# A change to a kernel

A Trainium2 kernel in raw Bass for eight cores. Each change is traced through the code before it is run; then its result is given, and at the end why.

## The inputs

From the reference program:

~~~python
D_MODEL = 1024
BATCH = 1
SEQ = 2048
DEPTH = 1
N_META = 16
GRID_W = 64
D_ATTN = D_MODEL // 2
N_HEADS = 8
N_KV_HEADS = 2
HEAD_DIM = D_ATTN // N_HEADS
KV_GROUP = N_HEADS // N_KV_HEADS
D_KV = N_KV_HEADS * HEAD_DIM
ROPE_AXIS_PAIRS = HEAD_DIM // 4
ROPE_THETA = 10000.0
Q_BLOCK = 128
D_POOL = D_MODEL // 2
POOL_WINDOWS = (2, 4, 8, 16)
N_POOL_GROUPS = len(POOL_WINDOWS)
POOL_GROUP = D_POOL // N_POOL_GROUPS
D_MIX = D_ATTN + D_POOL
D_IN = D_ATTN + 2 * D_KV + D_POOL
D_FF = -(-8 * D_MODEL // (3 * 256)) * 256
EPS = 1e-6
kernel_name = "hybrid_gqa_axialrope_multiscale_pool_swiglu"
_drawn_inputs = setup_inputs
def setup_inputs(seed: int = 0) -> dict:
    key = jax.random.key(seed)
    ks = jax.random.split(key, 14)
    f32 = jnp.float32
    def gain(k, shape):
        return 1.0 + 0.05 * jax.random.normal(k, shape, f32)
    return {
        "x": jax.random.normal(ks[0], (BATCH, SEQ, D_MODEL), f32),
        "meta_tokens": jax.random.normal(ks[1], (N_META, D_MODEL), f32),
        "norm_mix": gain(ks[2], (DEPTH, D_MODEL)),
        "w_in": jax.random.normal(ks[3], (DEPTH, D_MODEL, D_IN), f32) * D_MODEL ** -0.5,
        "q_norm": gain(ks[4], (DEPTH, HEAD_DIM)),
        "k_norm": gain(ks[5], (DEPTH, HEAD_DIM)),
        "attn_out_norm": gain(ks[6], (DEPTH, D_ATTN)),
        "w_pool": jax.random.normal(ks[7], (DEPTH, N_POOL_GROUPS, POOL_GROUP, POOL_GROUP), f32) * POOL_GROUP ** -0.5,
        "pool_scale": gain(ks[8], (DEPTH, D_POOL)),
        "w_out": jax.random.normal(ks[9], (DEPTH, D_MIX, D_MODEL), f32) * D_MIX ** -0.5,
        "norm_ffn": gain(ks[10], (DEPTH, D_MODEL)),
        "w_ffn_in": jax.random.normal(ks[11], (DEPTH, D_MODEL, 2 * D_FF), f32) * D_MODEL ** -0.5,
        "w_ffn_down": jax.random.normal(ks[12], (DEPTH, D_FF, D_MODEL), f32) * D_FF ** -0.5,
        "norm_final": gain(ks[13], (D_MODEL,)),
    }
def setup_inputs(seed=0):
    import zlib
    import numpy as np
    out = dict(_drawn_inputs(seed))
    spreads = {}
    factors = {}
    for name, (base, spread) in spreads.items():
        noise = np.random.default_rng([zlib.crc32(name.encode()), seed]).standard_normal(out[name].shape)
        drawn = base * np.exp(spread * noise) if base else spread * noise
        out[name] = __import__('jax').numpy.asarray(drawn.astype(out[name].dtype))
    for name, factor in factors.items():
        out[name] = (out[name] * factor).astype(out[name].dtype)
    return out
~~~

## The kernel

This version passes the check below. Parts that the changes do not touch are left out, as marked.

~~~python
# ... lines 1 to 4 stand in the diff
F32 = mybir.dt.float32
F32R = mybir.dt.float32r
ACT = mybir.ActivationFunctionType
ALU = mybir.AluOpType
AX = mybir.AxisListType
CORES = 8
P = 128
D = 1024
SEQ = 2048
META = 16
GRID_W = 64
HEADS, KV, HD = 8, 2, 64
HG = HEADS // KV
DA = HEADS * HD
DKV = KV * HD
DP = 512
GROUPS = 4
WINDOWS = (2, 4, 8, 16)
DFF = 2816
EPS = 1e-6
ROPE_THETA = 10000.0
L = META + SEQ
KT = D // P
OWN = SEQ // CORES
HALO = max(WINDOWS) // 2
EXT = META + 2 * HALO
XO = OWN + EXT
UW = OWN + 2 * HALO
CT = OWN // P
REST = CORES - 1
NT = SEQ // P
NKT = NT + 1
PAIRS = CORES + 1
FT = DFF // P
W_TILES = KT + 3 * FT
ROUNDED = 4
RAW = 8
def split_hi(act, hi, src, scale=1.0):
    return act.activation(hi, src, ACT.Copy, scale=scale)
# ... lines 44 to 49 left out
def project(nc, m, a, sem, sb):
    ident, ones, eps, ps = m.ident, m.ones, m.eps, m.ps
    X_RING, T_RING, W_RAW, W_RING, X_PAIRS, KV_RING = ROUNDED, 4, 8, 4, 4, 3
# ... lines 53 to 59 left out
    w_hi = [m.k_st[:, i // 2, SEQ // 2 + i % 2 * DA:SEQ // 2 + (i % 2 + 1) * DA] for i in range(W_RING)]
    w_lo = [m.v_lo[:, i // 2, 8 * (i % 2):8 * (i % 2) + 8].rearrange("p t n -> p (t n)") for i in range(W_RING)]
    o_room = m.o_sb[:].rearrange("p a n -> p (a n)")
    k_tok = o_room[:, 0:2 * CT * DKV].rearrange("p (s t g n) -> p s t g n", s=2, t=CT, g=KV)
    t2 = o_room[:, 2 * CT * DKV:3 * CT * DKV]
    x_hi = m.rounded[:].rearrange("p s (k n) -> p s k n", k=KT)
    x_tok = sb("x_tok", [P, T_RING, D])
    x_low = sb("x_lo", [P, X_RING, D], F32R)
    x_lo = x_low[:].rearrange("p s (k n) -> p s k n", k=KT)
    u_place = lambda x, k: x[:, (2 + k // 2) % X_RING, k % 2 * DP:(k % 2 + 1) * DP]
    wkv_hi = sb("wkv_hi", [P, KT, 2 * DKV], F32R)
    wkv_lo = sb("wkv_lo", [P, KT, 2 * DKV], F32R)
# ... lines 72 to 90 stand in the diff
    own_in = [sem(f"p_own_in{i}") for i in range(OWN_PARTS)]
    wkv_in = [sem(f"p_wkv_in{h}") for h in range(2)]
    x_in = [sem(f"p_x_in{j}") for j in range(X_PAIRS)]
# ... lines 94 to 100 left out
    u_used, u_copied, u_scaled = sem("p_u_used"), sem("p_u_copied"), sem("p_u_scaled")
    x_hi_done, x_lo_done = sem("p_x_hi_done"), sem("p_x_lo_done")
    ss_done, sd_done, rs_done = sem("p_ss_done"), sem("p_sd_done"), sem("p_rs_done")
# ... lines 104 to 117 stand in the diff
    def tiles(i):
        return (0, 1) if i == 0 else (NT,) if i == 1 else (CT * (i - 1), CT * (i - 1) + 1)
    def tiles_until(i):
        return sum(len(tiles(j)) for j in range(i + 1))
# ... lines 122 to 146 left out
        before, after = OWN + META, OWN + META + HALO
        return ((HALO, 0, OWN), (0, before, HALO), (HALO + OWN, after, HALO))
    def wait_u_low(eng, k):
        if k in U_POOL:
            eng.wait_ge(u_pool_lo, U_POOL.index(k) + 1)
        else:
            eng.wait_ge(u_lo_done, k + 1 - sum(c < k for c in U_POOL))
    def sync(sp):
        half = KT // 2
        def load_tokens(n):
            t, r = TILES[n], width(TILES[n])
            if n >= T_RING:
                sp.wait_ge(ss_done, n - T_RING + 1)
            sp.dma_start(x_tok[0:r, n % T_RING, :], a["x_tok"][t * P:t * P + r]).then_inc(tok_in[n % T_RING], 16)
        def load_x(c):
            if c in (2, 3):
                sp.wait_ge(w_lo_done, (c - 1) * W_RAW // 2)
            elif c >= X_PAIRS:
                sp.wait_ge(x_lo_done, CT * (c - X_PAIRS + 1))
            sp.dma_start(x_raw[:, slot_of(c)], a["x_rest"][c]).then_inc(x_in[slot_of(c)], 16)
        def load_u(h):
            sp.wait_ge(x_lo_done, CT * (4 + h))
            for k in range(half * h, half * (h + 1)):
                sp.dma_start(u_raw[:, k, :], a["w_qu"][KT + k]).then_inc(u_in[h], 16)
        sp.dma_start(g_in[:], a["norm_mix"]).then_inc(g_in_in, 16)
        for i, g in enumerate(("q_norm", "k_norm")):
            sp.dma_start(g_row[:, i * HD:(i + 1) * HD], a[g].unsqueeze(0)).then_inc(g_row_in, 16)
        for i in range(OWN_PARTS):
            sp.dma_start(part(m.x_own, i), part(a["x_own"], i)).then_inc(own_in[i], 16)
            for w in range(PART * i, PART * (i + 1)):
# ... lines 177 to 186 stand in the diff
        load_tokens(4)
        sp.dma_start(rope[:, FIRST + 1:], a["rope"][:, FIRST + 1:]).then_inc(rope_in[1], 16)
        for c in range(2, REST):
# ... lines 190 to 192 left out
        for n in range(2 * REST + 1, NKT):
# ... lines 194 to 196 left out
    def scalar(act, q_high, k_one_copy):
# ... lines 198 to 205 left out
        def split_u(k):
            act.wait_ge(u_in[2 * k // KT], 16 * KT // 2)
            act.wait_ge(kv_done, NKT - CT if k < KT // 2 else NKT)
            if k in U_POOL:
                act.wait_ge(u_gained, U_POOL.index(k) + 1)
                split_hi(act, u_place(m.rounded, k), u_raw[:, k, :]).then_inc(u_hi_done, 1)
            else:
                split_hi(act, u_place(m.rounded, k), u_raw[:, k, :], g_in[:, k:k + 1]).then_inc(u_hi_done, 1)
# ... lines 214 to 216 left out
        def split(t):
            c = x_pair(t)
            act.wait_ge(x_in[slot_of(c)], 16 * (c // X_PAIRS + 1))
            if t - X_RING >= CT:
                act.wait_ge(kv_done, TILES.index(t - X_RING) + 1)
            split_hi(act, hi_lo(t)[0], raw_tile(t)).then_inc(x_hi_done, 1)
        def square(n):
            r, x = width(TILES[n]), x_tok[:, n % T_RING, :]
            act.wait_ge(tok_in[n % T_RING], 16 * (n // T_RING + 1))
            act.activation(x[0:r], x[0:r], ACT.Square, accum_out=ss[0:r, n:n + 1]).then_inc(ss_done, 1)
        def deviations(i):
            n0, n1, r = tiles_until(i) - len(tiles(i)), tiles_until(i), width(tiles(i)[0])
            act.wait_ge(ss_done, n1)
            act.activation(sd[0:r, n0:n1], ss[0:r, n0:n1], ACT.Sqrt, scale=1.0 / D, bias=eps[0:r]).then_inc(sd_done, 1)
        def key_square(i):
            n, r = len(tiles(i)), rows(i)
# ... lines 233 to 244 stand in the diff
            split_hi(act, m.k_st[0:HD, :, keys(i)],
# ... lines 246 to 258 stand in the diff
            split_own(i)
            for w in range(PART * i, PART * (i + 1)):
# ... lines 261 to 283 stand in the diff
        for i in range(3, PAIRS):
# ... lines 285 to 292 stand in the diff
            square(2 * i - 1)
            head_norm(i - 1)
            if i == PAIRS - 1:
                split_u(2)
                split_u(3)
            square(2 * i)
# ... lines 299 to 305 stand in the diff
        key_hi(PAIRS - 3)
        split_u(4)
        split_u(5)
        head_norm(PAIRS - 1)
        split_u(6)
        split_u(7)
        key_hi(PAIRS - 2)
        k_one_copy(0)
        key_hi(PAIRS - 1)
        k_one_copy(1)
        act.wait_ge(u_used, KT)
        for u0, c0, n in u_segments():
            act.copy(m.u_sb[:, :, u0:u0 + n], ps[:, U:U + GROUPS, c0:c0 + n]).then_inc(u_copied, 1)
    def vector(dve, chunk_maximum, tail_maximum):
        steps = [0]
        def link(ins):
            steps[0] += 1
            ins.then_inc(dve_step, 1)
            dve.wait_ge(dve_step, steps[0])
        def split_own(i):
            dve.wait_ge(xo_hi_done, i + 1)
            dve.tensor_tensor(part(xo_lo, i), part(m.x_own, i), part(xo_hi, i).bitcast(F32), ALU.subtract).then_inc(xo_lo_done, 1)
        def split_w(w):
            dve.wait_ge(w_hi_done, w + 1)
            dve.scalar_tensor_tensor(w_lo[w % W_RING], w_raw[:, w, :], g_in[:, w:w + 1], w_hi[w % W_RING].bitcast(F32),
                                     ALU.mult, ALU.subtract).then_inc(w_lo_done, 1)
        def split_u(k):
            dve.wait_ge(u_hi_done, k + 1)
            dve.scalar_tensor_tensor(u_place(x_low, k), u_raw[:, k, :], g_in[:, k:k + 1], u_place(m.rounded, k).bitcast(F32),
                                     ALU.mult, ALU.subtract).then_inc(u_lo_done, 1)
        def split_kv(k):
            dve.wait_ge(wkv_hi_done, k + 1)
            dve.scalar_tensor_tensor(wkv_lo[:, k, :], wkv_raw[:, k, :], g_in[:, k:k + 1], wkv_hi[:, k, :].bitcast(F32),
                                     ALU.mult, ALU.subtract).then_inc(wkv_lo_done, 1)
# ... lines 340 to 346 stand in the diff
            g = g_qk[:, which, :]
            dve.tensor_tensor(out[:, :, 0:HD], table[:, :, 0:HD], g.unsqueeze(1).broadcast_to([P, n, HD]), ALU.mult)
            halves = lambda x: x.rearrange("p t (b n) -> p t b n", b=2)
            turned = g.rearrange("p (b n) -> p b n", b=2)[:, ::-1, :].unsqueeze(1).broadcast_to([P, n, 2, HD // 2])
            link(dve.tensor_tensor(halves(out[:, :, HD:]), halves(table[:, :, HD:]), turned, ALU.mult))
        def turned(x):
            return x.rearrange("p h (b n) -> p h b n", b=2)[:, :, ::-1, :]
        def key_post(i):
            n, r, t0, n0 = len(tiles(i)), rows(i), tiles(i)[0], tiles_until(i) - len(tiles(i))
            both = ps[0:r, i % KV_RING, :].rearrange("p (t s g n) -> p t s g n", t=CT, s=2, g=KV)
            k, v = both[:, 0:n, 0], both[:, 0:n, 1]
# ... lines 358 to 370 stand in the diff
                dve.tensor_tensor(half(whole(t2)[:, j]), turned(k[:, j]), sin, ALU.mult)
            for j in range(n):
                last = dve.scalar_tensor_tensor(m.v_lo[0:r, :, t0 + j], v[:, j], rs[0:r, n0 + j:n0 + j + 1],
                                                m.v_hi[0:r, :, t0 + j, 0:HD].bitcast(F32), ALU.mult, ALU.subtract)
            link(last)
            link(dve.tensor_tensor(k, k, rope[0:r, n0:n0 + n, 0:HD].unsqueeze(2).broadcast_to([r, n, KV, HD]), ALU.mult))
            link(dve.tensor_tensor(k, k, whole(t2), ALU.add))
            dve.wait_ge(head_sd, i + 1)
            link(dve.reciprocal(rsh[0:r, 0:n], sdh[0:r, 0:n]))
            if i >= 2:
                dve.wait_ge(kt_done, i - 1)
            dve.tensor_tensor(k_tok[0:r, i % 2, 0:n], k, rsh[0:r, 0:n].unsqueeze(3).broadcast_to([r, n, KV, HD]),
                              ALU.mult).then_inc(k_post, 1)
        def key_lo(i):
            w = keys(i).stop - keys(i).start
# ... lines 386 to 409 stand in the diff
            split_own(i)
            for w in range(PART * i, PART * (i + 1)):
                split_w(w)
        for k in range(KT):
# ... lines 414 to 457 stand in the diff
        steps = [0]
        def split(t):
            pool.wait_ge(x_hi_done, t - CT + 1)
            hi, lo = hi_lo(t)
            pool.tensor_tensor(lo, raw_tile(t), hi.bitcast(F32), ALU.subtract).then_inc(x_lo_done, 1)
        def query_out(j):
# ... lines 464 to 466 left out
            for g in range(KV):
                for dup in range(2):
                    last = pool.tensor_tensor(m.q_raw[:, KV * j + g, :, dup * HD:(dup + 1) * HD],
                                              q_rot[:, j, g * HG * HD:(g + 1) * HG * HD].rearrange("p (h n) -> p h n", n=HD),
                                              rsq[:, j, g * HG:(g + 1) * HG].unsqueeze(2).broadcast_to([P, HG, HD]), ALU.mult)
            last.then_inc(q_post, 1)
        def gain_u(k):
            pool.wait_ge(u_in[2 * k // KT], 16 * KT // 2)
            pool.tensor_scalar(u_raw[:, k, :], u_raw[:, k, :], g_in[:, k:k + 1], None, ALU.mult).then_inc(u_gained, 1)
        def split_u(k):
            pool.wait_ge(u_hi_done, k + 1)
            pool.tensor_tensor(u_place(x_low, k), u_raw[:, k, :], u_place(m.rounded, k).bitcast(F32), ALU.subtract).then_inc(u_pool_lo, 1)
        for t in range(CT, NT):
            split(t)
            if t == CT + 3:
                pool.wait_ge(const_in, 16)
                pool.wait_ge(rs_done, 2)
                for n, o in enumerate((0, 1, NT)):
                    r = width(o)
                    pool.tensor_scalar(rs_diag[0:r, columns(o)], ident[0:r, 0:r], rs[0:r, n:n + 1], None, ALU.mult).then_inc(diag_done, 1)
# ... lines 487 to 490 left out
        for h in range(2):
            for k in U_POOL[2 * h:2 * h + 2]:
                gain_u(k)
            for k in U_POOL[2 * h:2 * h + 2]:
                split_u(k)
        pool.wait_ge(ss_done, NKT)
        pool.wait_ge(u_pool_lo, len(U_POOL))
# ... lines 498 to 503 stand in the diff
            pool.tensor_tensor(m.u_sb[:, :, u0:u0 + n], m.u_sb[:, :, u0:u0 + n],
                               rs_b[:, c0:c0 + n].unsqueeze(1).broadcast_to([P, GROUPS, n]), ALU.mult).then_inc(u_scaled, 1)
        pool.wait_ge(u_scaled, 3)
    def tensor(pe, turn_q, score_tail, first_chunk):
        def queries(k):
# ... lines 509 to 511 left out
            for j in range(CT):
                t = slice(j * P, (j + 1) * P)
                last = matmul3(pe, ps[:, Q + j, :], xo_hi[:, k, t], xo_lo[:, k, t], w_hi[k % W_RING], w_lo[k % W_RING],
                               k == 0, k == KT - 1)
            last.then_inc(w_used, 1)
        def pool_input(k):
            wait_u_low(pe, k)
            hi, lo = u_place(m.rounded, k), u_place(x_low, k)
            for f in range(GROUPS):
                c = slice(f * P, (f + 1) * P)
                last = matmul3(pe, ps[:, U + f, 0:XO], hi[:, c], lo[:, c], xo_hi[:, k, :], xo_lo[:, k, :], k == 0, k == KT - 1)
            last.then_inc(u_used, 1)
        def keys_values(i, j):
# ... lines 525 to 527 left out
            if i >= KV_RING and j == 0:
                pe.wait_ge(k_post, i - KV_RING + 1)
# ... lines 530 to 536 left out
        def turn_keys(i):
            r = rows(i)
            pe.wait_ge(k_post, i + 1)
            if i:
                pe.wait_ge(k_lo_done, i)
            else:
                pe.wait_ge(const_in, 16)
            for g in range(KV):
                for j in range(len(tiles(i))):
                    c0 = g * OWN + j * P
                    last = pe.transpose(ps[0:HD, KTURN, c0:c0 + r], k_tok[0:r, i % 2, j, g], ident[0:r, 0:r])
            last.then_inc(kt_done, 1)
        def spread_norms():
            pe.wait_ge(diag_done, 3)
            for t in (0, 1, NT):
# ... lines 552 to 558 stand in the diff
        pe.matmul(ps[:, KTURN, 0:2 * HD], ones[0:1, :], g_row, start=True, stop=True).then_inc(g_spread, 1)
        for k in range(KT):
            queries(k)
# ... lines 562 to 574 stand in the diff
            if i == TURN_AT:
                pe.wait_ge(q_post, CT)
                turn_q()
            if i == TAIL_AT:
                pe.wait_ge(k_lo_done, 2)
                score_tail()
        pe.wait_ge(m.chunk_max, 2)
        for k in range(3):
# ... lines 583 to 596 stand in the diff
    m.k_post, m.kv_done, m.u_used, m.x_lo_done, m.u_copied = k_post, kv_done, u_used, x_lo_done, u_copied
    m.wait_u_low, m.k_hi_done, m.k_lo_done = wait_u_low, k_hi_done, k_lo_done
    m.project = (sync, scalar, vector, gpsimd, tensor)
def encode(nc, m, a):
    W = HG * P
    ROW = 2 * HD
    HALF = SEQ // 2
    CHUNKS = 2 * HG
    SCALE = HD ** -0.5
    RING, P_RING = 9, 7
# ... lines 607 to 616 stand in the diff
    STEPS = CT * KV
    VALUES, MISC = m.VALUES, 7
    HI = 4
    OUT_PAIRS = KT // 2
    POOL_OUT = (0, 1)
    TILE_AT = {t: w for w, t in enumerate(stream_order())}
# ... lines 623 to 626 left out
    ATTENTION, POOLING = 0, 1
    POOL_CUTS = (3, 4)
    LAST = GROUPS // 2
    with ExitStack() as ctx:
        sem = lambda n: ctx.enter_context(nc.semaphore(n))
        ident, ps, q_raw, eps, ones = m.ident, m.ps, m.q_raw, m.eps, m.ones
# ... lines 633 to 636 left out
        with ExitStack() as attention:
# ... lines 638 to 641 left out
            p_lo = sb("p_lo", [P, RING, W], F32R)
            q_lo = sb("q_lo", [HD + 1, KV, W], F32R)
            y_sb = sb("y_sb", [P, GROUPS, OWN])
            window_sums = [sb(f"window_sums{j}", [P, UW]) for j in range(2)]
            corr = sb("corr", [P, GROUPS, HALO])
            wp_raw = sb("wp_raw", [P, GROUPS, P])
# ... lines 648 to 678 left out
        const_in, windows, pooled = sem("a_const_in"), sem("a_windows"), sem("a_pooled")
# ... lines 680 to 688 left out
        pool_lo_done = sem("a_pool_lo_done")
# ... lines 690 to 716 left out
        def low(subtract, eng, s, kt):
            n, r = NKT * s + kt, rows(kt)
            eng.wait_ge(hi_done, n + 1)
            subtract(p_lo[0:r, n % RING, :], probs[0:r, n % P_RING, :], p_hi[0:r, n % RING, :].bitcast(F32),
                     ALU.subtract).then_inc(pool_lo_done if on_pool(n) else lo_done, 1)
        def wait_cut(eng, w):
            if w in POOL_CUTS:
                eng.wait_ge(pool_cut, POOL_CUTS.index(w) + 1)
# ... lines 725 to 734 left out
        def _(sp):
            def load_w(w):
                if w < 2 * OUT_PAIRS:
                    half = POOLING if w < OUT_PAIRS else ATTENTION
# ... lines 739 to 742 left out
                sp.dma_start(dst, src).then_inc(m.w_in[w % RAW], 16)
            first_sync(sp)
            for dst, src in ((m.g_mix, "mix_norm"), (m.g_ffn, "norm_ffn"), (m.g_final, "norm_final")):
                sp.dma_start(dst[:], a[src]).then_inc(m.gains_in, 16)
            sp.wait_ge(m.k_post, PAIRS)
            sp.wait_ge(m.u_used, KT)
            sp.dma_start(corr[:], a["corr"]).then_inc(const_in, 16)
            sp.dma_start(wp_raw[:], a["w_pool"].rearrange("g p n -> p g n")).then_inc(const_in, 16)
            sp.wait_ge(m.x_lo_done, NT - CT)
            for k in (KT - 2, KT - 1):
                m.wait_u_low(sp, k)
            for w in range(RAW):
                load_w(w)
            for w in range(RAW, W_TILES):
                wait_cut(sp, w - RAW)
                load_w(w)
            by_dve = [k for k in range(KT) if k not in POOL_OUT]
            for i, k in enumerate(by_dve):
# ... lines 761 to 763 left out
                sp.wait_ge(y_out_done, i + 1)
                sp.dma_start(a["out"][:, first:k + 1, :], y_out[:, first:k + 1, :]).then_inc(out_store, 16)
            for i, k in enumerate(POOL_OUT):
                sp.wait_ge(y_out_pool, i + 1)
                sp.dma_start(a["out"][:, k:k + 1, :], y_out[:, k:k + 1, :]).then_inc(out_store, 16)
            sp.wait_ge(out_store, 16 * (len(by_dve) // 2 + len(by_dve) % 2 + len(POOL_OUT)))
        @block.gpsimd
        def _(pool):
            def ones_row(g):
# ... lines 773 to 784 stand in the diff
                            pool.wait_ge(y_copied, 1)
                            pool.tensor_tensor(sq_y[:], y_sb[:], y_sb[:], ALU.mult).then_inc(sq_y_done, 1)
                        else:
                            pool.wait_ge(sq_y_done, i)
                            n = GROUPS >> i
                            pool.tensor_tensor(sq_y[:, 0:n], sq_y[:, 0:n], sq_y[:, n:2 * n], ALU.add).then_inc(sq_y_done, 1)
            for w in POOL_CUTS:
# ... lines 792 to 794 left out
                pool.tensor_tensor(w_lo[w % HI], m.w_raw[:, w % RAW, :], w_hi[w % HI].bitcast(F32), ALU.subtract).then_inc(pool_cut, 1)
            for b in range(OUT_PAIRS):
                pool.wait_ge(base_scaled, b + 1)
                pool.tensor_tensor(x2[:, pair(b), :], x2[:, pair(b), :], m.x_own[:, pair(b), 0:OWN], ALU.add).then_inc(base_done, 1)
            pool.wait_ge(sq2_done, 2)
            pool.tensor_tensor(sum_x2[:], sq_x2[:, 0, :], sq_x2[:, 1, :], ALU.add).then_inc(sum2_done, 1)
            pool.wait_ge(sq2_done, 3)
            pool.wait_ge(sum2_done, 1)
            pool.tensor_tensor(sum_x2[:], sum_x2[:], sq_x2[:, 0, :], ALU.add).then_inc(sum2_done, 1)
            pool.wait_ge(rs2_done, 1)
            for f in range(FT):
                pool.wait_ge(silu_done, f + 1)
                pool.tensor_tensor(silu[:, f % 2, :], silu[:, f % 2, :], rs2[:], ALU.mult).then_inc(scaled_done, 1)
            pool.wait_ge(out_scaled, len(POOL_OUT))
            pool.wait_ge(rsb3_copied, 1)
            for k in POOL_OUT:
                pool.tensor_tensor(y_out[:, k, :], y_out[:, k, :], rs3_b[:], ALU.mult).then_inc(y_out_pool, 1)
        @block.tensor
        def _(pe):
# ... lines 814 to 819 left out
            def score_chunk(x, g, c):
                h, half = c // 2, c % 2
# ... lines 822 to 837 left out
            def first_chunk(c):
                h, half, bank = c % HG, c // HG, FIRST_BANKS[c]
                if c == 0:
                    pe.wait_ge(q_hi_done, 1)
                if c == 1:
                    pe.wait_ge(tail_max, 1)
                if bank in FIRST_BANKS[:c]:
                    pe.wait_ge(chunk_max, max(i for i in range(c) if FIRST_BANKS[i] == bank) + 1)
                for b in range(2):
                    k0 = HALF * half + 512 * b
                    last = pe.matmul(ps[:, bank + b, :], q_hi[:, 0, h * P:(h + 1) * P], m.k_st[:, 0, k0:k0 + 512], start=True, stop=True)
                last.then_inc(chunk_done, 1)
# ... lines 850 to 854 left out
            def score(s, g, kt):
# ... lines 856 to 862 left out
                if kt >= 2 or s > 0:
                    pe.wait_ge(exp_done, NKT * s + kt - 1)
# ... lines 865 to 867 left out
            def values(s, g, kt):
                r = rows(kt)
                wait_low(pe, NKT * s + kt)
# ... lines 871 to 1000 left out
        def _(act):
# ... lines 1002 to 1004 left out
            def exp(s, g, kt):
# ... lines 1006 to 1009 left out
                act.activation(probs[0:r, n % P_RING, :], ps[0:r, 4 + (g + kt) % 2, :], ACT.Exp,
                               scale=SCALE).then_inc(exp_done, 1)
# ... lines 1012 to 1055 left out
            def mixer_norm(i):
                act.wait_ge(ss_mix_done if i == ATTENTION else y_summed, 1)
                act.activation(rs_mix[:, i, :], ps[:, MIX_SUMS, i * OWN:(i + 1) * OWN], ACT.Sqrt, scale=1.0 / DA,
                               bias=eps[:]).then_inc(sd_mix_done, 1)
# ... lines 1060 to 1122 left out
        def _(dve):
            def chunk_maximum(x, g, c):
                h, half = c // 2, c % 2
                dve.wait_ge(chunk_done, CHUNKS * x + c + 1)
                dve.tensor_reduce(mx[:, g, h, half:half + 1], ps[:, 2 * half:2 * half + 2, :].rearrange("p b n -> p (b n)"),
                                  AX.X, ALU.max).then_inc(chunk_max, 1)
# ... lines 1129 to 1186 left out
            def x2_low(d):
                dve.wait_ge(h_hi_done, d + 1)
                dve.scalar_tensor_tensor(h_lo[:, d, :], x2[:, d, :], g_ffn[:, d:d + 1], h_hi[:, d, :].bitcast(F32),
                                         ALU.mult, ALU.subtract).then_inc(h_lo_done, 1)
# ... lines 1191 to 1235 left out
            for b in range(OUT_PAIRS):
                dve.wait_ge(w_used, OUT_PAIRS + b + 1)
                dve.wait_ge(base_done, b + 1)
                dve.tensor_tensor(flat(x2, b), ps[:, WIDE + b, :], flat(x2, b), ALU.add).then_inc(x2_done, 1)
# ... lines 1240 to 1250 left out
            for f in range(FT):
                dve.wait_ge(w_used, TILE_AT["gate", f] + 1)
                dve.tensor_tensor(gate[:, f % 2, :], ps[:, f % 2, 0:OWN], rs2[:], ALU.mult).then_inc(gate_done, 1)
# ... lines 1254 to 1258 left out
                dve.tensor_tensor(gu[:, f % 2, :], silu[:, f % 2, :], ps[:, UP + f % 2, 0:OWN], ALU.mult).then_inc(gu_done, 1)
                split_w(TILE_AT["up", f] + HI)
                dve.wait_ge(gu_hi_done, f + 1)
                dve.tensor_tensor(gu_lo[:, f % 3, :], gu[:, f % 2, :], gu_hi[:, f % 3, :].bitcast(F32),
                                  ALU.subtract).then_inc(gu_lo_done, 1)
                if f:
                    split_w(TILE_AT["down", f - 1] + HI)
            for b in range(OUT_PAIRS):
                dve.wait_ge(down_done, b + 1)
                dve.tensor_tensor(flat(x2, b), ps[:, WIDE + b, :], flat(x2, b), ALU.add).then_inc(x3_done, 1)
# ... lines 1269 to 1271 left out
            for h in range(CT):
                dve.tensor_scalar(rs3_diag[:, tokens(h)], ident[:], rs3[:, h:h + 1], None, ALU.mult).then_inc(diag3_done, 1)
            dve.wait_ge(rsb3_done, CT)
            for k in range(KT):
# ... lines 1276 to 1291 stand in the diff
            have *= 2
            h = have // 2
            ahead = reach - have // 2
            lo, hi = a0 - ahead, b0 + ahead
            dst = sums[(have.bit_length() + g) % 2]
            before, behind = (1, 0) if have == 2 else (h // 2, h // 2)
            link(pool.tensor_tensor(dst[:, lo:hi], src[:, lo - before:hi - before], src[:, lo + behind:hi + behind], ALU.add))
            src = dst
# ... lines 1300 to 1309 stand in the diff
        if f < FT:
            order += [("gate", f), ("up", f)]
        if f:
            order.append(("down", f - 1))
    return order
def build(nc, a):
    m = Shared()
    with ExitStack() as ctx:
        sb = lambda n, s, d=F32: ctx.enter_context(nc.sbuf_tensor(n, s, d))
        sem = lambda n: ctx.enter_context(nc.semaphore(n))
        m.ident, m.ones, m.eps = sb("ident", [P, P]), sb("ones", [P, P]), sb("eps", [P, 1])
        m.ps = ctx.enter_context(nc.psum_tensor("ps", [P, 8, 512], F32))
        m.VALUES = 6
        m.g_mix, m.g_ffn, m.g_final = sb("g_mix", [P, KT]), sb("g_ffn", [P, KT]), sb("g_final", [P, KT])
        m.gains_in, m.chunk_max = sem("gains_in"), sem("chunk_max")
# ... lines 1325 to 1330 stand in the diff
        m.o_sb = sb("o_sb", [P, GROUPS, OWN])
        m.rounded = sb("rounded", [P, ROUNDED, D], F32R)
        m.d_hi, m.d_lo = (m.rounded[:, i, :].rearrange("p (g n) -> p g n", g=GROUPS) for i in range(2))
        m.y_hi, m.y_lo = m.d_hi, m.d_lo
        m.wp_hi, m.wp_lo = (m.rounded[:, 2, i * DP:(i + 1) * DP].rearrange("p (g n) -> p g n", g=GROUPS) for i in range(2))
        with ExitStack() as kv:
            kvb = lambda n, s, d=F32: kv.enter_context(nc.sbuf_tensor(n, s, d))
            m.k_st = kvb("k_st", [P, KV, L], F32R)
            m.v_hi = kvb("v_hi", [P, KV, NKT, 2 * HD], F32R)
            m.v_lo = kvb("v_lo", [P, KV, NKT, HD], F32R)
            m.q_raw = kvb("q_raw", [P, CT * KV, HG, 2 * HD + 1])
            with ExitStack() as early:
                m.u_sb = early.enter_context(nc.sbuf_tensor("u_sb", [P, GROUPS, UW], F32))
            m.w_over_u = kvb("w_over_u", [P, GROUPS * UW], F32R)
            encode(nc, m, a)
def rope_table():
# ... lines 1347 to 1355 left out
    cos, sin = np.cos(ang), np.sin(ang)
    table = np.stack([cos, cos, -sin, sin], 1)
    return table.reshape(L, 2 * HD).astype(f32)
def core_tables(core):
    table = rope_table()
    order = [(core + i) % CORES for i in range(CORES)]
    rope = np.zeros((NKT, P, 2 * HD), np.float32)
    rope[:NT] = np.concatenate([table[c * OWN:(c + 1) * OWN] for c in order]).reshape(NT, P, 2 * HD)
    rope[NT, :META] = table[SEQ:]
    rope = np.concatenate([rope[:CT], rope[NT:], rope[CT:NT]])
    corr = np.ones((P, GROUPS, HALO), np.float32)
# ... lines 1367 to 1371 left out
def kernel(x, meta_tokens, norm_mix, w_in, q_norm, k_norm, attn_out_norm, w_pool, pool_scale, w_out,
# ... lines 1373 to 1379 left out
    turned = lambda t: np.ascontiguousarray(t.T.reshape(KT, P, -1).transpose(1, 0, 2))
# ... lines 1381 to 1395 left out
    for core in range(CORES):
        rope, corr = core_tables(core)
# ... lines 1398 to 1409 left out
~~~

## The check

Each version is built for the chip and then run in the instruction-level simulator with its race detector on. The run must end, and the outputs must be finite and agree with the reference within bounds. A version can fail by a data race, a semaphore race, a deadlock, NaN or inf, wrong values, a read of memory that it has not written, or a refusal by the build. The simulator fills memory that was never written with NaN and refuses most reads of bytes that still belong to an earlier tile. The race detector takes semaphore waits and drains, with what follows from them, as order. Queue order serves between TensorE's matmuls and transposes, except in the row-tile case below; on another engine it does not order a compute instruction's write after an earlier compute instruction's read, whatever the distance. It also counts as data races, when nothing orders them, two engines on one PSUM bank and 32-partition quadrant, reads included; two matmuls from different row tiles of one tiling mode into one bank and quadrant; and two Pool instructions in which different Q7 cores both read or both write the same 16 partitions, the cores being counted from each operand's start partition. A wait on an engine's compute instruction covers its earlier compute instructions. Most reads of SBUF or PSUM bytes last written under another tensor's name are refused, padding included.

## Change 1, to the kernel above

~~~diff
--- before.py
+++ after.py
@@ -1,4 +1,5 @@
 from contextlib import ExitStack
+from functools import partial
 import numpy as np
 import concourse.bass as bass
 import concourse.mybir as mybir
@@ -72,19 +73,18 @@
     xo_hi = sb("xo_hi", [P, KT, XO], F32R)
     xo_lo = sb("xo_lo", [P, KT, XO], F32R)
     q_rot = sb("q_rot", [P, CT, DA])
-    q_other = sb("q_other", [P, DA])
-    q_sq = sb("q_sq", [P, DA])
+    q_other = o_room[:, 0:DA]
+    q_sq = sb("q_sq", [P, CT, HEADS, HD + 1])
     rope = sb("rope", [P, NKT, 2 * HD])
     rope_q = sb("rope_q", [P, CT, 2 * HD])
     g_in = sb("g_in", [P, KT])
     g_qk = sb("g_qk", [P, 2, HD])
-    k_sq = sb("k_sq", [P, CT, KV, HD])
-    ss, sd, rs, css = sb("ss", [P, NKT]), sb("sd", [P, NKT]), sb("rs", [P, NKT]), sb("css", [P, NKT])
+    k_sq = sb("k_sq", [P, CT, KV, HD + 1])
+    ss, sd, rs = sb("ss", [P, NKT]), sb("sd", [P, NKT]), sb("rs", [P, NKT])
     ssh, sdh, rsh = sb("ssh", [P, CT, KV]), sb("sdh", [P, CT, KV]), sb("rsh", [P, CT, KV])
     ssq, sdq, rsq = sb("ssq", [P, CT, HEADS]), sb("sdq", [P, CT, HEADS]), sb("rsq", [P, CT, HEADS])
-    eps2 = sb("eps2", [P, 1])
-    rs_diag = sb("rs_diag", [P, XO])
-    rs_b = q_sq[:, 0:XO]
+    rs_diag = m.u_sb[:].rearrange("p g n -> p (g n)")[:, 0:XO]
+    rs_b = m.rs_b
     g_row = rs_diag[0:1, 0:2 * HD]
     g_in_in, g_row_in, g_spread, const_in = sem("p_g_in_in"), sem("p_g_row_in"), sem("p_g_spread"), sem("p_const_in")
     rope_in = [sem(f"p_rope_in{j}") for j in range(2)]
@@ -104,14 +104,16 @@
     kv_done = sem("p_kv_done")
     k_sq_done, ssh_done, head_sd, k_post = sem("p_k_sq_done"), sem("p_ssh_done"), sem("p_head_sd"), sem("p_k_post")
     kt_done, k_hi_done, k_lo_done = sem("p_kt_done"), sem("p_k_hi_done"), sem("p_k_lo_done")
-    q_added = sem("p_q_added")
+    q_rotated, v_hi_done = sem("p_q_rotated"), sem("p_v_hi_done")
+    q_eps_done = sem("p_q_eps_done")
     q_sq_done, q_ssh_done, q_head_sd, q_turn_done, q_post = (sem("p_q_sq_done"), sem("p_q_ssh_done"), sem("p_q_head_sd"),
                                                              sem("p_q_turn_done"), sem("p_q_post"))
     diag_done, rsb_done, rsb_copied = sem("p_diag_done"), sem("p_rsb_done"), sem("p_rsb_copied")
     dve_step, pool_step = sem("p_dve_step"), sem("p_pool_step")
     KTURN, NORMS, Q, U = 3, 4, 5, 4
     NORMS_AT, TURN_AT, TAIL_AT = 4, 5, 6
-    U_POOL = (1, 3, 5)
+    U_POOL = (0, 1, 3, 5)
+    V_ACT = PAIRS - 2
     ORDER = (0, CORES, *range(1, CORES))
     TILES = (0, 1, NT, *range(CT, NT))
     FIRST = 2
@@ -177,10 +179,10 @@
                 sp.dma_start(w_raw[:, w, :], a["w_qu"][w]).then_inc(w_in[w], 16)
         for h in range(2):
             sp.dma_start(wkv_raw[:, h * half:(h + 1) * half, :], a["w_kv"][:, h * half:(h + 1) * half, :]).then_inc(wkv_in[h], 16)
+        sp.dma_start(rope[:, 0:FIRST + 1], a["rope"][:, 0:FIRST + 1]).then_inc(rope_in[0], 16)
         load_x(0)
         for n in range(FIRST + 1):
             load_tokens(n)
-        sp.dma_start(rope[:, 0:FIRST + 1], a["rope"][:, 0:FIRST + 1]).then_inc(rope_in[0], 16)
         sp.dma_start(ident[:], a["ident"]).then_inc(const_in, 16)
         load_x(1)
         load_tokens(3)
@@ -233,12 +235,21 @@
             act.wait_ge(kv_done, tiles_until(i))
             if i:
                 act.wait_ge(ssh_done, i)
-            k = ps[0:r, i % KV_RING, :].rearrange("p (t s g n) -> p t s g n", t=CT, s=2, g=KV)[:, 0:n, 0]
-            act.activation(k_sq[0:r, 0:n], k, ACT.Square).then_inc(k_sq_done, 1)
+            n0 = tiles_until(i) - n
+            both = ps[0:r, i % KV_RING, :].rearrange("p (t s g n) -> p t s g n", t=CT, s=2, g=KV)
+            if i >= V_ACT:
+                act.wait_ge(rs_done, i + 1)
+                for j in range(n):
+                    act.activation(m.v_hi[0:r, :, tiles(i)[j], 0:HD], both[:, j, 1], ACT.Copy,
+                                   scale=rs[0:r, n0 + j:n0 + j + 1]).then_inc(v_hi_done, 1)
+            act.wait_ge(sd_done, i + 1)
+            act.activation(k_sq[0:r, 0:n, :, HD:], sd[0:r, n0:n0 + n].unsqueeze(2).unsqueeze(3).broadcast_to([r, n, KV, 1]),
+                           ACT.Square, scale=(HD * EPS) ** 0.5)
+            act.activation(k_sq[0:r, 0:n, :, 0:HD], both[:, 0:n, 0], ACT.Square).then_inc(k_sq_done, 1)
         def head_norm(i):
             n, r = len(tiles(i)), rows(i)
             act.wait_ge(ssh_done, i + 1)
-            act.activation(sdh[0:r, 0:n], ssh[0:r, 0:n], ACT.Sqrt, scale=1.0 / HD, bias=eps2[0:r]).then_inc(head_sd, 1)
+            act.activation(sdh[0:r, 0:n], ssh[0:r, 0:n], ACT.Sqrt, scale=1.0 / HD).then_inc(head_sd, 1)
         def key_hi(i):
             w = keys(i).stop - keys(i).start
             act.wait_ge(kt_done, i + 1)
@@ -246,13 +257,15 @@
                      ps[0:HD, KTURN, :].rearrange("p (g n) -> p g n", g=KV)[:, :, 0:w]).then_inc(k_hi_done, 1)
         def query_square(j):
             act.wait_ge(w_used, KT)
-            if j:
-                act.wait_ge(q_ssh_done, j)
-            act.activation(q_sq[:], ps[:, Q + j, :], ACT.Square).then_inc(q_sq_done, 1)
+            act.activation(q_sq[:, j, :, 0:HD], ps[:, Q + j, :].rearrange("p (h n) -> p h n", n=HD), ACT.Square).then_inc(q_sq_done, 1)
+        def query_eps():
+            act.wait_ge(sd_done, 1)
+            act.activation(q_sq[:, :, :, HD:], sd[:, 0:CT].unsqueeze(2).unsqueeze(3).broadcast_to([P, CT, HEADS, 1]), ACT.Square,
+                           scale=(HD * EPS) ** 0.5).then_inc(q_eps_done, 1)
         def query_norm(j):
             act.wait_ge(q_ssh_done, j + 1)
-            act.activation(sdq[:, j], ssq[:, j], ACT.Sqrt, scale=1.0 / HD, bias=eps2[:]).then_inc(q_head_sd, 1)
-        act.wait_ge(m.consts_set, 3)
+            act.activation(sdq[:, j], ssq[:, j], ACT.Sqrt, scale=1.0 / HD).then_inc(q_head_sd, 1)
+        act.wait_ge(m.consts_set, 2)
         act.activation(sd[:, 0:1], eps[:], ACT.Sqrt)
         act.wait_ge(g_in_in, 16)
         for i in range(OWN_PARTS):
@@ -261,23 +274,22 @@
                 split_w(w)
         for k in range(KT):
             split_kv(k)
+        query_square(0)
+        query_square(1)
         split(CT)
         split(CT + 1)
         square(0)
         square(1)
         deviations(0)
+        query_eps()
         key_square(0)
         square(2)
         deviations(1)
+        split(CT + 2)
+        split(CT + 3)
         head_norm(0)
         key_square(1)
-        query_square(0)
-        split(CT + 2)
-        split(CT + 3)
         head_norm(1)
-        query_square(1)
-        query_norm(0)
-        query_norm(1)
         square(3)
         square(4)
         deviations(2)
@@ -285,8 +297,12 @@
             key_square(i - 1)
             if i + 1 < PAIRS:
                 split(tiles(i + 1)[0])
+            key_hi(i - 3)
+            if i + 1 < PAIRS:
                 split(tiles(i + 1)[1])
-            key_hi(i - 3)
+            if i == 3:
+                query_norm(0)
+                query_norm(1)
             if i == PAIRS - 1:
                 split_u(0)
                 split_u(1)
@@ -299,7 +315,7 @@
             deviations(i)
             if i == NORMS_AT + 1:
                 act.wait_ge(rsb_done, 1)
-                act.copy(rs_b, ps[:, NORMS, 0:XO]).then_inc(rsb_copied, 1)
+                act.copy(rs_b[:], ps[:, NORMS, 0:XO]).then_inc(rsb_copied, 1)
             if i == TURN_AT + 1:
                 q_high()
         key_square(PAIRS - 1)
@@ -340,7 +356,6 @@
         def norms(i):
             n0, n1, r = tiles_until(i) - len(tiles(i)), tiles_until(i), width(tiles(i)[0])
             dve.wait_ge(sd_done, i + 1)
-            dve.tensor_scalar(css[0:r, n0:n1], ss[0:r, n0:n1], HD * EPS / D, None, ALU.mult)
             dve.reciprocal(rs[0:r, n0:n1], sd[0:r, n0:n1]).then_inc(rs_done, 1)
         def gains(out, table, which):
             n = table.shape[1]
@@ -358,13 +373,13 @@
             whole = lambda x: x[0:r, 0:n * DKV].rearrange("p (t g n) -> p t g n", t=n, g=KV)
             dve.wait_ge(rs_done, i + 1)
             dve.wait_ge(k_sq_done, i + 1)
-            link(dve.tensor_reduce(ssh[0:r, 0:n], k_sq[0:r, 0:n], AX.X, ALU.add))
-            for j in range(n):
-                last = dve.tensor_scalar(ssh[0:r, j], ssh[0:r, j], css[0:r, n0 + j:n0 + j + 1], None, ALU.add)
-            last.then_inc(ssh_done, 1)
-            for j in range(n):
-                last = dve.tensor_scalar(m.v_hi[0:r, :, t0 + j, 0:HD], v[:, j], rs[0:r, n0 + j:n0 + j + 1], None, ALU.mult)
-            link(last)
+            dve.tensor_reduce(ssh[0:r, 0:n], k_sq[0:r, 0:n], AX.X, ALU.add).then_inc(ssh_done, 1)
+            if i < V_ACT:
+                for j in range(n):
+                    last = dve.tensor_scalar(m.v_hi[0:r, :, t0 + j, 0:HD], v[:, j], rs[0:r, n0 + j:n0 + j + 1], None, ALU.mult)
+                link(last)
+            else:
+                dve.wait_ge(v_hi_done, CT * (i - V_ACT + 1))
             for j in range(n):
                 half = lambda x: x.rearrange("p g (b n) -> p g b n", b=2)
                 sin = rope[0:r, n0 + j, HD:].rearrange("p (b n) -> p b n", b=2).unsqueeze(1).broadcast_to([r, KV, 2, HD // 2])
@@ -386,24 +401,23 @@
             dve.wait_ge(k_hi_done, i + 1)
             dve.tensor_tensor(m.k_st[HD:P, :, keys(i)], ps[0:HD, KTURN, :].rearrange("p (g n) -> p g n", g=KV)[:, :, 0:w],
                               m.k_st[0:HD, :, keys(i)].bitcast(F32), ALU.subtract).then_inc(k_lo_done, 1)
-        def query_post(j):
+        def query_rotate(j):
             q = ps[:, Q + j, :].rearrange("p (h n) -> p h n", n=HD)
             whole = lambda x: x.rearrange("p (h n) -> p h n", n=HD)
             half = lambda x: whole(x).rearrange("p h (b n) -> p h b n", b=2)
             dve.wait_ge(q_sq_done, j + 1)
-            link(dve.tensor_reduce(ssq[:, j], whole(q_sq[:]), AX.X, ALU.add))
-            dve.tensor_scalar(ssq[:, j], ssq[:, j], css[:, j:j + 1], None, ALU.add).then_inc(q_ssh_done, 1)
             sin = rope_q[:, j, HD:].rearrange("p (b n) -> p b n", b=2).unsqueeze(1).broadcast_to([P, HEADS, 2, HD // 2])
-            link(dve.tensor_tensor(half(q_other[:]), turned(q), sin, ALU.mult))
+            link(dve.tensor_tensor(half(q_other), turned(q), sin, ALU.mult))
             link(dve.tensor_tensor(q, q, rope_q[:, j, 0:HD].unsqueeze(1).broadcast_to([P, HEADS, HD]), ALU.mult))
-            dve.tensor_tensor(whole(q_rot[:, j]), q, whole(q_other[:]), ALU.add).then_inc(q_added, 1)
+            link(dve.tensor_tensor(whole(q_rot[:, j]), q, whole(q_other), ALU.add))
+        def query_sums(j):
+            dve.wait_ge(q_eps_done, 1)
+            dve.tensor_reduce(ssq[:, j], q_sq[:, j], AX.X, ALU.add).then_inc(q_ssh_done, 1)
         def query_reciprocal(j):
-            dve.wait_ge(q_added, j + 1)
             dve.wait_ge(q_head_sd, j + 1)
             dve.reciprocal(rsq[:, j], sdq[:, j]).then_inc(q_turn_done, 1)
         dve.memset(eps[:], EPS).then_inc(m.consts_set, 1)
         dve.memset(ones[:], 1.0).then_inc(m.consts_set, 1)
-        dve.memset(eps2[:], EPS * EPS).then_inc(m.consts_set, 1)
         dve.memset(m.v_hi[:, :, :, HD:].bitcast(F32), 1.0).then_inc(m.v_ones_set, 1)
         dve.wait_ge(g_in_in, 16)
         for i in range(OWN_PARTS):
@@ -414,44 +428,41 @@
             split_kv(k)
         dve.wait_ge(g_spread, 1)
         link(dve.tensor_copy(g_qk[:], ps[:, KTURN, 0:2 * HD].rearrange("p (i n) -> p i n", i=2)))
-        norms(0)
-        norms(1)
         dve.wait_ge(rope_in[0], 16)
         gains(rope_q[:], rope[:, 0:CT], 0)
         gains(rope[:, 0:FIRST + 1], rope[:, 0:FIRST + 1], 1)
+        query_rotate(0)
+        query_rotate(1)
+        norms(0)
         key_post(0)
+        norms(1)
         key_post(1)
-        query_post(0)
-        query_post(1)
-        query_reciprocal(0)
-        query_reciprocal(1)
+        query_sums(0)
+        query_sums(1)
         dve.wait_ge(rope_in[1], 16)
         gains(rope[:, FIRST + 1:], rope[:, FIRST + 1:], 1)
         for i in range(3, PAIRS):
-            if i >= PAIRS - 2:
-                key_lo(i - 3)
-            if i == PAIRS - 1:
-                split_u(0)
+            norms(i - 1)
+            key_post(i - 1)
+            key_lo(i - 3)
+            if i == 3:
+                query_reciprocal(0)
+                query_reciprocal(1)
             if i == TAIL_AT + 1:
                 tail_maximum()
-            norms(i - 1)
-            key_post(i - 1)
-            if i < PAIRS - 2:
-                key_lo(i - 3)
-            if i == PAIRS - 2:
-                chunk_maximum(0)
-                chunk_maximum(1)
+        chunk_maximum(0)
+        chunk_maximum(1)
+        norms(PAIRS - 1)
         split_u(2)
         key_lo(PAIRS - 3)
-        norms(PAIRS - 1)
         key_post(PAIRS - 1)
+        key_lo(PAIRS - 2)
+        split_u(4)
+        key_lo(PAIRS - 1)
         chunk_maximum(2)
-        split_u(4)
-        key_lo(PAIRS - 2)
+        split_u(6)
+        split_u(7)
         chunk_maximum(3)
-        split_u(6)
-        key_lo(PAIRS - 1)
-        split_u(7)
         for c in range(HG, 2 * HG):
             chunk_maximum(c)
     def gpsimd(pool, ones_row):
@@ -498,6 +509,8 @@
         ones_row(0)
         pool.wait_ge(u_used, KT)
         ones_row(1)
+        scale_pooling(pool)
+    def scale_pooling(pool):
         pool.wait_ge(rsb_copied, 1)
         pool.wait_ge(u_copied, 3)
         for u0, c0, n in u_segments():
@@ -552,7 +565,7 @@
                 r = width(t)
                 last = pe.matmul(ps[:, NORMS, columns(t)], ones[0:r, :], rs_diag[0:r, columns(t)], start=True, stop=True)
             last.then_inc(rsb_done, 1)
-        pe.wait_ge(m.consts_set, 3)
+        pe.wait_ge(m.consts_set, 2)
         for _ in range(WARM):
             pe.matmul(ps[:, NORMS, 0:P], ones[:], ones[:], start=True, stop=True)
         pe.wait_ge(g_row_in, 16 * 2)
@@ -562,13 +575,11 @@
         for i in range(PAIRS):
             for j in range(len(tiles(i))):
                 keys_values(i, j)
-                if i == 3 and j == 0:
-                    turn_keys(0)
-                if i == PAIRS - 2 and j == 0:
-                    pe.wait_ge(k_lo_done, 5)
-                    first_chunk(0)
-                    first_chunk(1)
-            if i >= 3:
+            if i == PAIRS - 2:
+                pe.wait_ge(k_lo_done, 5)
+                first_chunk(0)
+                first_chunk(1)
+            if i >= 2:
                 turn_keys(i - 2)
             if i == NORMS_AT:
                 spread_norms()
@@ -583,14 +594,13 @@
             pool_input(k)
         turn_keys(PAIRS - 2)
         pool_input(3)
-        pe.wait_ge(k_post, PAIRS)
+        turn_keys(PAIRS - 1)
+        pool_input(4)
         first_chunk(2)
-        pool_input(4)
+        pool_input(5)
+        pe.wait_ge(k_lo_done, PAIRS)
         first_chunk(3)
-        pool_input(5)
-        turn_keys(PAIRS - 1)
         pool_input(6)
-        pe.wait_ge(k_lo_done, PAIRS)
         for c in range(HG, 2 * HG):
             first_chunk(c)
         pool_input(7)
@@ -607,10 +617,11 @@
     LAG = 5
     CHUNK_AT = (1, 3, 4, 6, 7, 9, 10, 12)
     TAIL_AT, Q2_AT = 8, 15
-    FIRST_BANKS = (4, 6, 0, 0, 2, 0, 2, 0)
-    FIRST_MAX, K_ONE_PARTS, K_ONE_AT = 2, (0, 7 * OWN, L), 8
+    FIRST_BANKS = (4, 6, 0, 2, 0, 2, 0, 2)
+    FIRST_MAX, K_ONE_PARTS, K_ONE_AT = 0, (0, 7 * OWN, L), 8
     OUT_AT, LAST_OUT_AT = (14, 16), (13, 15)
-    POOL_FROM = 8
+    POOL_FROM = 4
+    WINDOWS_AT = ((0, 14), (1, 4), (1, 10), (2, 4), (2, 10), (2, 14))
     POOL_AT = (0, 2, 5, 7, 9, 11, 13, 15)
     FIRST_AT = 10
     MAP_AT, Y_COPY_AT, Y_HI_AT, Y_SQ_AT = 1, 2, (5, 7, 9, 11), (4, 7, 10)
@@ -773,12 +784,13 @@
                 pool.memset(k_one[HD:HD + 1, g].bitcast(F32), 1.0).then_inc(ones_set, 1)
                 pool.wait_ge(ones_set, g + 1)
             first_gpsimd(pool, ones_row)
-            pooling_windows(pool, m, window_sums, corr, wp_raw, const_in, windows)
-            pool.sem_inc(pooled, 1)
+            parts = pooling_windows(pool, m, window_sums, corr, wp_raw, const_in, windows, pooled)
             for s in range(STEPS):
                 for kt in range(NKT):
                     if on_pool(NKT * s + kt):
                         low(pool.tensor_tensor, pool, s, kt)
+                    if (s, kt) in WINDOWS_AT:
+                        parts[WINDOWS_AT.index((s, kt))]()
                     if s == STEPS - 1 and kt in Y_SQ_AT:
                         i = Y_SQ_AT.index(kt)
                         if i == 0:
@@ -1276,16 +1288,17 @@
                 if k not in POOL_OUT:
                     dve.scalar_tensor_tensor(y_out[:, k, :], x2[:, k, :], g_final[:, k:k + 1], ps[:, OUT_NORMS, 0:OWN], ALU.mult,
                                              ALU.mult).then_inc(y_out_done, 1)
-def pooling_windows(pool, m, sums, corr, wp_raw, const_in, chain):
+def pooling_windows(pool, m, sums, corr, wp_raw, const_in, chain, pooled):
     u = m.u_sb
     n = [0]
     def link(ins):
         n[0] += 1
         ins.then_inc(chain, 1)
         pool.wait_ge(chain, n[0])
-    pool.wait_ge(const_in, 32)
     a0, b0 = HALO, HALO + OWN
-    for g, w in enumerate(WINDOWS):
+    def group(g, w):
+        if g == 0:
+            pool.wait_ge(const_in, 32)
         src, have = u[:, g, :], 1
         reach = w // 2
         while have < w:
@@ -1300,10 +1313,14 @@
         link(pool.tensor_scalar(src[:, a0:b0], src[:, a0:b0], 1.0 / w, 1.0, ALU.mult, ALU.mult))
         link(pool.tensor_tensor(src[:, b0 - HALO:b0], src[:, b0 - HALO:b0], corr[:, g, :], ALU.mult))
         link(pool.tensor_tensor(u[:, g, a0:b0], src[:, a0:b0], u[:, g, a0:b0], ALU.subtract))
-    link(pool.tensor_copy(m.d_hi, u[:, :, a0:b0]))
-    link(pool.tensor_tensor(m.d_lo, u[:, :, a0:b0], m.d_hi.bitcast(F32), ALU.subtract))
-    link(pool.tensor_copy(m.wp_hi, wp_raw[:]))
-    link(pool.tensor_tensor(m.wp_lo, wp_raw[:], m.wp_hi.bitcast(F32), ALU.subtract))
+    def split_channels():
+        link(pool.tensor_copy(m.d_hi, u[:, :, a0:b0]))
+        link(pool.tensor_tensor(m.d_lo, u[:, :, a0:b0], m.d_hi.bitcast(F32), ALU.subtract))
+    def split_weights():
+        link(pool.tensor_copy(m.wp_hi, wp_raw[:]))
+        link(pool.tensor_tensor(m.wp_lo, wp_raw[:], m.wp_hi.bitcast(F32), ALU.subtract))
+        pool.sem_inc(pooled, 1)
+    return (*(partial(group, g, w) for g, w in enumerate(WINDOWS)), split_channels, split_weights)
 def stream_order():
     order = [("out", d) for d in range(KT)]
     for f in range(FT + 1):
@@ -1325,6 +1342,7 @@
         m.consts_set, m.v_ones_set, m.u_ready = sem("consts_set"), sem("v_ones_set"), sem("u_ready")
         m.w_in = [sem(f"w_in{j}") for j in range(RAW)]
         m.q_hi = sb("q_hi", [P, KV, HG * P], F32R)
+        m.rs_b = sb("rs_b", [P, XO])
         m.mx, m.mx_all = sb("mx", [P, KV, HG, 3]), sb("mx_all", [P, HG])
         m.x_own = sb("x_own", [P, KT, XO])
         m.w_raw = sb("ws_raw", [P, RAW, D])
~~~

### Trace

1. The hunks, in order.
- `partial` is imported.
- `q_other` becomes `o_room[:, 0:DA]`. `q_sq` and `k_sq` gain a 65th column. `css` and `eps2` go. `rs_diag` moves into `m.u_sb`, `rs_b` into a new `m.rs_b`.
- Semaphores: `q_added` goes; `q_rotated`, `v_hi_done`, `q_eps_done` arrive. `U_POOL` becomes (0, 1, 3, 5); `V_ACT` is 7.
- SP loads the first rope part earlier.
- ACT: the eps term is squared into the new columns, ACT writes `v_hi` for pairs 7 and 8, and calls move.
- DVE: `query_post` splits into rotate and sums, and the order changes.
- Pool: `scale_pooling` is split off.
- PE: `turn_keys` and `first_chunk` move. `consts_set` waits drop to 2.
- `encode`: `FIRST_BANKS`, `FIRST_MAX`, `POOL_FROM` and `WINDOWS_AT` change; pooling runs in six parts.

2. Does the eps term keep its value? The old variance was (sum + ss·HD·EPS/D)/HD + EPS². The new column is HD·EPS·sd², with sd² = ss/D + EPS. Divided by HD it gives EPS·ss/D + EPS², the same. `query_eps` waits `sd_done` 1, so `sd[:, 0:2]` is written. `key_square` waits `sd_done` i+1. All 65 columns are written before each reduce: `k_sq_done` is on the later ACT instruction, and `query_sums` waits `q_eps_done`, which follows both query squares on ACT.

3. `q_other` covers words 0 to 511 of `o_sb`, exactly `k_tok`; `t2` is 512 to 767. Can they collide? All three operations of `query_rotate` are linked, and both rotates precede `key_post(0)`, the first writer of `k_tok`. Both names resolve to `o_sb`, so the bytes keep one owner. `q_rot` is linked too, which replaces `q_added`, and `q_turn_done` comes later on DVE.

4. `rs_diag` takes 288 of 1088 words of `u_sb`. The g row is read there by the PE matmul that increments `g_spread`. Pool overwrites it after `rs_done` 2, and DVE's norms come after its wait on `g_spread`. ACT's later copies into `u_sb` wait `u_used` 8, which covers the earlier `spread_norms` matmuls. The three segments (256 + 8 + 8) refill all 272 columns. `m.rs_b` and `m.u_sb` exist before `encode` is called.

5. DVE same-engine hazards, since `link` calls went. `ssh` is rewritten by pair i after pair i-1's `dve.wait_ge(head_sd, i)`, which covers ACT's read. `sdh` is rewritten after `ssh_done` i+1, later on DVE than the previous reciprocal. `k_sq` is rewritten after `ssh_done` i. `rsh` is rewritten after several links of the same pair, which cover the earlier multiply. The removed `link` on `v_hi` for i >= 7 is replaced by `v_hi_done` 2, then 4, matching two increments per pair.

6. ACT reading V in banks 1 and 2: it waits `kv_done` and `rs_done` i+1, while DVE enters bank i%3 only after `k_sq_done` i+1, which follows the V copies. `split_hi` uses ACT Copy with a pointer scale into F32R already, so the operand form is legal. Query squares read bank 5 or 6 before DVE's rotate of that bank, by `q_sq_done`.

7. Early deadlock run. `key_post(0)` needs `head_norm(0)`, which follows `split(4)` and `split(5)`; for t = 4, t-4 = 0 is below CT, so only the `x_in` wait applies and load 1 is unconditional. Pool stops at t=5 for `rs_done` 2, now after `key_post(0)`; nothing there needs Pool past t=5. At i=3 ACT's `key_hi(0)` needs `turn_keys(0)`, which PE now issues at i=2 on `k_post` 1. `query_norm` needs `q_ssh_done`, which is before DVE's loop.

8. Middle run, i=7. PE waits `k_lo_done` 5: `key_lo(4)` is in DVE's i=7, `key_hi(4)` in ACT's i=7, `turn_keys(4)` in PE's i=6. `first_chunk(1)` waits `tail_max`, and `tail_maximum` follows `key_lo(4)` with `score_tail` already issued at PE i=6. ACT's i=8 `key_square(7)` needs `rs_done` 8, from `norms(7)`, whose `deviations(7)` ran at ACT i=7.

9. Tail run. `key_square(8)` needs `rs_done` 9; DVE reaches `norms(8)` after `chunk_maximum(1)`, already satisfiable. `key_lo(6)` needs `key_hi(6)`, next on ACT. `key_post(8)` needs `head_norm(8)`, behind `split_u(4)` and `split_u(5)`; `u_gained` 4 comes from Pool after `split_u(1)`. PE `turn_keys(7)` needs `k_lo_done` 7, then `key_lo(7)`, `turn_keys(8)`, `key_hi(8)`, `key_lo(8)` follow in turn. The inside of `k_one_copy(0)` is left out; the printed Pool waits ahead of `ones_row(0)` are `ss_done` 17 and `u_pool_lo` 4, both reachable by then.

10. `U_POOL` counts: `u_pool_lo` 1 to 4 for k = 0, 1, 3, 5; `u_lo_done` for 2, 4, 6, 7 is 1, 2, 3, 4 by the formula, matching DVE's four calls. Pool now does `gain_u(5)` before `split_u(3)`; `load_u(1)` needs `x_lo_done` 10, long past.

11. Banks for the chunks: chunk 2 uses 0 and 1 after `turn_keys(8)` saw `k_post` 9. Chunk 3 uses 2 and 3, and bank 3 is KTURN. Is its last reader done? `pe.wait_ge(k_lo_done, PAIRS)` stands before `first_chunk(3)`, and `key_lo` follows `key_hi`. Chunks 4 to 7 wait `chunk_max` 3, 4, 5, 6, and DVE takes maxima in order 0 to 7. Chunk 2 reads keys below 1024, covered by `k_lo_done` 5. The use of `FIRST_MAX` is not printed.

12. Pooling parts: (0,14), (1,4), (1,10), (2,4) run the four groups, (2,10) and (2,14) the splits. Every operation is linked through one counter, `const_in` 32 is waited in group 0, and `pooled` rises after the last link. `scale_pooling` ends on `u_scaled` 3. `u_sb` shares bytes with `w_over_u`, whose writer and waits are left out; the constants place `FIRST_AT` apparently in the final step, after (2,14). That is not settled by the lines.

13. `consts_set` now gets two increments; both printed waits ask 2. Space: the project phase changes by about +2112 + 16 - 2048 - 68 - 4 - 1152, plus 1152 for `m.rs_b`, near zero; later phases hold 1152 bytes more per partition, and their total cannot be formed.

14. No printed line yields a fault. The riskiest new access is `first_chunk(3)` into bank 3, closed by `pe.wait_ge(k_lo_done, PAIRS)`; next is the longer life of `u_sb` against `w_over_u`, whose guard is unseen. The forecast is a pass, with a data race there as the main alternative.

Verdict before the run: it passes the check (chance of passing: 76 in 100).

### Result

The version passed the check. It also gave the right result on a Trainium2 chip.

## Why change 1 passed

A near version failed with a data race:

~~~text
RaceCondition: Single-core race (core 0)
READ(q_rot) without proper synchronization with prior op WRITE(p_lo) which is Pool instruction #43, but this READ is only synchronized with Pool instructions through #40.
Prior Instruction I-359 :  PL TensorTensor wait:S[a_hi_done]>=9 out=[dt.float32r@p_lo_set+4096:[[4608, 128], [1, 512]]] in=[dt.float32@probs_set+512:[[3584, 128], [1, 512]], dt.float32@p_hi_set+4096:[[4608, 128], [1, 512]]] op=AluOpType.subtract  update:S[a_pool_lo_done]++1
[cut]
~~~

From that version to this one (the hunks that bear on the fault; one other is left out):

~~~diff
--- before.py
+++ after.py
@@ -84,6 +84,6 @@
     ssh, sdh, rsh = sb("ssh", [P, CT, KV]), sb("sdh", [P, CT, KV]), sb("rsh", [P, CT, KV])
     ssq, sdq, rsq = sb("ssq", [P, CT, HEADS]), sb("sdq", [P, CT, HEADS]), sb("rsq", [P, CT, HEADS])
-    rs_diag = sb("rs_diag", [P, XO])
-    rs_b = q_rot[:].rearrange("p j n -> p (j n)")[:, 0:XO]
+    rs_diag = m.u_sb[:].rearrange("p g n -> p (g n)")[:, 0:XO]
+    rs_b = m.rs_b
     g_row = rs_diag[0:1, 0:2 * HD]
     g_in_in, g_row_in, g_spread, const_in = sem("p_g_in_in"), sem("p_g_row_in"), sem("p_g_spread"), sem("p_const_in")
@@ -511,4 +510,5 @@
         pool.wait_ge(u_used, KT)
         ones_row(1)
+        scale_pooling(pool)
     def scale_pooling(pool):
         pool.wait_ge(rsb_copied, 1)
@@ -607,5 +607,4 @@
     m.k_post, m.kv_done, m.u_used, m.x_lo_done, m.u_copied = k_post, kv_done, u_used, x_lo_done, u_copied
     m.wait_u_low, m.k_hi_done, m.k_lo_done = wait_u_low, k_hi_done, k_lo_done
-    m.scale_pooling = scale_pooling
     m.project = (sync, scalar, vector, gpsimd, tensor)
 def encode(nc, m, a):
@@ -623,5 +622,5 @@
     OUT_AT, LAST_OUT_AT = (14, 16), (13, 15)
     POOL_FROM = 4
-    WINDOWS_AT = ((0, 8), (0, 14), (1, 4), (1, 10), (2, 4), (2, 10), (2, 14))
+    WINDOWS_AT = ((0, 14), (1, 4), (1, 10), (2, 4), (2, 10), (2, 14))
     POOL_AT = (0, 2, 5, 7, 9, 11, 13, 15)
     FIRST_AT = 10
@@ -1322,5 +1321,5 @@
         link(pool.tensor_tensor(m.wp_lo, wp_raw[:], m.wp_hi.bitcast(F32), ALU.subtract))
         pool.sem_inc(pooled, 1)
-    return (lambda: m.scale_pooling(pool), *(partial(group, g, w) for g, w in enumerate(WINDOWS)), split_channels, split_weights)
+    return (*(partial(group, g, w) for g, w in enumerate(WINDOWS)), split_channels, split_weights)
 def stream_order():
     order = [("out", d) for d in range(KT)]
@@ -1344,4 +1343,5 @@
         m.w_in = [sem(f"w_in{j}") for j in range(RAW)]
         m.q_hi = sb("q_hi", [P, KV, HG * P], F32R)
+        m.rs_b = sb("rs_b", [P, XO])
         m.mx, m.mx_all = sb("mx", [P, KV, HG, 3]), sb("mx_all", [P, HG])
         m.x_own = sb("x_own", [P, KT, XO])
~~~

The easiest break was the lifetime of `rs_b`, which `scale_pooling` reads last. Here `m.rs_b = sb("rs_b", [P, XO])` is allocated in `build`, outside both `project` and the attention buffers. `scale_pooling(pool)` also runs at the end of `gpsimd`, before any Pool `low`, and closes with `pool.wait_ge(u_scaled, 3)`.

The near version laid `rs_b` on `q_rot` and made `scale_pooling` the first pooling part, at (0, 8). The message names a Pool write of `p_lo` at offset 4096. That is slot 8 (8 x 512), and `a_hi_done>=9` gives n = 8, so it is `low` at s = 0, kt = 8. The printed loop calls `low` first and `parts[...]()` next, so the only printed read of `q_rot` after that write is the multiply by `rs_b` that follows. The reader's own line is cut.

The report shows `q_rot` and `p_lo` sharing bytes. By then `low` has put probability remainders over the norms, so a wait before the read would not have saved the values. No chip run of the near version is given.

Two rules decide it. A buffer read in a later phase must not sit on bytes that the phase reuses before that read (from the code). The race detector does not take Pool queue order as order for a read after a Pool write (from the message; the Trainium skill's GPSIMD page warns of it only where a different Q7 core wrote the partitions, while here both operands start at the same partition).

The trace in hindsight. The forecast was right. Step 4 came nearest, with "`m.rs_b` and `m.u_sb` exist before `encode` is called", and step 12 noted that `scale_pooling` ends on `u_scaled` 3. Neither asked whether `rs_b` outlives its last read, which is where the near version broke; step 14 named bank 3 and `w_over_u` as the risks instead.

Recounted: the space terms of step 13 sum to 8 bytes, `k_lo_done` 5 covers tiles 0 to 7, and chunks 4 to 7 wait for `chunk_max` 3 to 6.

Step 12 rested on left-out lines for `w_over_u` and on a guess about `FIRST_AT`. Steps 9, 11 and 13 also left a doubt over unprinted lines. The simulator pass settles these for its check, and the separate chip run gave the right result.

To carry over. When a change defers a reader into a later phase, check that each buffer it reads is not carved from a tensor of the earlier phase whose bytes the later phase reuses before that read; a semaphore wait between the new writer and that read would end the race but not restore the values.
